# A change to a kernel

A Trainium2 kernel in Tile. Each change is traced through the code before it is run; then its result is given, and at the end why.

## The inputs

From the reference program:

~~~python
D_MODEL = 1024
BATCH = 1
SEQ = 1024
DEPTH = 1
GRID_W = 64
HEAD_DIM = 64
NA_HEADS = 8
NA_KH_MAX = 8
NA_KW = 16
NA_WIDTH = NA_HEADS * HEAD_DIM
SWA_Q_HEADS = 8
SWA_KV_HEADS = 2
SWA_WINDOW = 128
SWA_BLOCK = 128
SWA_Q_WIDTH = SWA_Q_HEADS * HEAD_DIM
SWA_KV_WIDTH = SWA_KV_HEADS * HEAD_DIM
ROPE_THETA = 500000.0
ROPE_DIM = HEAD_DIM // 4
D_FF = 4 * D_MODEL
IN_WIDTH = 3 * NA_WIDTH + SWA_Q_WIDTH + 2 * SWA_KV_WIDTH + 2 * D_MODEL
IN_SPLITS = [
    NA_WIDTH,
    2 * NA_WIDTH,
    3 * NA_WIDTH,
    3 * NA_WIDTH + SWA_Q_WIDTH,
    3 * NA_WIDTH + SWA_Q_WIDTH + SWA_KV_WIDTH,
    3 * NA_WIDTH + SWA_Q_WIDTH + 2 * SWA_KV_WIDTH,
    3 * NA_WIDTH + SWA_Q_WIDTH + 2 * SWA_KV_WIDTH + D_MODEL,
]
DEEPNORM_ALPHA = (2.0 * DEPTH) ** 0.25
DEEPNORM_BETA = (8.0 * DEPTH) ** -0.25
LN_EPS = 1e-5
MASK_VALUE = -1e30
kernel_name = "hybrid_natten_swa_gated_deepnorm_encoder"
_drawn_inputs = setup_inputs
def setup_inputs(seed: int = 0) -> dict:
    key = jax.random.key(seed)
    ks = jax.random.split(key, 24)
    f32 = jnp.float32
    beta = DEEPNORM_BETA
    def nrm(k, shape, scale):
        return jax.random.normal(k, shape, f32) * scale
    col_scale = jnp.concatenate([
        jnp.ones((2 * NA_WIDTH,), f32), jnp.full((NA_WIDTH,), beta, f32),
        jnp.ones((SWA_Q_WIDTH + SWA_KV_WIDTH,), f32), jnp.full((SWA_KV_WIDTH,), beta, f32),
        jnp.ones((2 * D_MODEL,), f32)])
    w_in = nrm(ks[1], (DEPTH, D_MODEL, IN_WIDTH), D_MODEL ** -0.5) * col_scale
    return {
        "x": jax.random.normal(ks[0], (BATCH, SEQ, D_MODEL), f32),
        "ln0_g": 1.0 + nrm(ks[2], (D_MODEL,), 0.05),
        "ln0_b": nrm(ks[3], (D_MODEL,), 0.02),
        "w_in": w_in,
        "b_in": nrm(ks[4], (DEPTH, IN_WIDTH), 0.02),
        "na_rpb": nrm(ks[5], (DEPTH, NA_HEADS, 2 * NA_KH_MAX - 1, 2 * NA_KW - 1), 0.1),
        "swa_sink": nrm(ks[6], (DEPTH, SWA_Q_HEADS), 0.5),
        "w_branch_na": nrm(ks[7], (DEPTH, NA_WIDTH, D_MODEL), NA_WIDTH ** -0.5 * beta),
        "w_branch_swa": nrm(ks[8], (DEPTH, SWA_Q_WIDTH, D_MODEL), SWA_Q_WIDTH ** -0.5 * beta),
        "w_out": nrm(ks[9], (DEPTH, D_MODEL, D_MODEL), D_MODEL ** -0.5 * beta),
        "b_out": nrm(ks[10], (DEPTH, D_MODEL), 0.02),
        "ln1_g": 1.0 + nrm(ks[11], (DEPTH, D_MODEL), 0.05),
        "ln1_b": nrm(ks[12], (DEPTH, D_MODEL), 0.02),
        "w_ff1": nrm(ks[13], (DEPTH, D_MODEL, D_FF), D_MODEL ** -0.5 * beta),
        "b_ff1": nrm(ks[14], (DEPTH, D_FF), 0.02),
        "w_ff2": nrm(ks[15], (DEPTH, D_FF, D_MODEL), D_FF ** -0.5 * beta),
        "b_ff2": nrm(ks[16], (DEPTH, D_MODEL), 0.02),
        "ln2_g": 1.0 + nrm(ks[17], (DEPTH, D_MODEL), 0.05),
        "ln2_b": nrm(ks[18], (DEPTH, D_MODEL), 0.02),
    }
def setup_inputs(seed=0):
    import zlib
    import numpy as np
    out = dict(_drawn_inputs(seed))
    spreads = {}
    factors = {'ln0_b': 2.981,
     'b_in': 8.0,
     'na_rpb': 8.0,
     'swa_sink': 8.0,
     'w_branch_na': 3.9,
     'w_branch_swa': 5.052,
     'w_out': 3.07,
     'b_out': 3.455,
     'ln1_b': 2.88,
     'b_ff1': 6.77,
     'b_ff2': 3.496,
     'ln2_b': 2.908}
    for name, (base, spread) in spreads.items():
        noise = np.random.default_rng([zlib.crc32(name.encode()), seed]).standard_normal(out[name].shape)
        drawn = base * np.exp(spread * noise) if base else spread * noise
        out[name] = __import__('jax').numpy.asarray(drawn.astype(out[name].dtype))
    for name, factor in factors.items():
        out[name] = (out[name] * factor).astype(out[name].dtype)
    return out
~~~

## The kernel

This version passes the check below. Lines that stand in the diff are not repeated here, as marked.

~~~python
import math
from contextlib import ExitStack
import numpy as np
import concourse.bass as bass
import concourse.tile as tile
from concourse import mybir
from concourse._compat import with_exitstack
F32 = mybir.dt.float32
F32R = mybir.dt.float32r
AF = mybir.ActivationFunctionType
ALU = mybir.AluOpType
P = 128
D = 1024
S = 1024
NK = D // P
GW = 64
ROWS = S // GW
NCG = 8
DFF = 4096
ALPHA = 2.0 ** 0.25
EPS = 1e-5
NEG = -1e30
C_QK = 0
C_V = 8
C_QB = 12
C_KB = 16
C_VB = 17
C_G = 18
# ... lines 29 to 35 stand in the diff
                  ident_d, masks_d, rope_d, out):
    nc = tc.nc
    PE, ACT, DVE, POOL = nc.tensor, nc.scalar, nc.vector, nc.gpsimd
    def b32(ap):
        return ap.bitcast(F32)
    cp = ctx.enter_context(tc.tile_pool(name="const", bufs=1))
    r3p = ctx.enter_context(tc.tile_pool(name="r3p", bufs=1))
    r1p = ctx.enter_context(tc.tile_pool(name="r1p", bufs=1))
    wp = ctx.enter_context(tc.tile_pool(name="wp", bufs=3))
    pp = ctx.enter_context(tc.tile_pool(name="pp", bufs=2, space=bass.MemoryType.PSUM))
    dp = ctx.enter_context(tc.tile_pool(name="dp", bufs=1, space=bass.MemoryType.DRAM))
    pstags = ("mm", "s", "t", "o")
    def psum(tag):
        return pp.tile([P, 512], F32, tag=tag, name=f"ps_{tag}")
    ident = cp.tile([P, P], F32, name="ident")
    nc.sync.dma_start(ident, ident_d)
    prm = cp.tile([P, N_PAR], F32, name="prm")
    nc.scalar.dma_start(prm, par)
    snk = cp.tile([P, 2, 8], F32, name="snk")
    nc.scalar.dma_start(snk[:, 0, :], sink.partition_broadcast(P))
    mhalf = cp.tile([P, 1], F32, name="mhalf")
# ... lines 57 to 64 stand in the diff
    def ln_stats(z, pool, tag):
        st = pool.tile([P, 2, 6], F32, tag=tag + "st", name="st", bufs=2)
        mv = pool.tile([P, 4], F32, tag=tag + "mv", name="mv", bufs=3)
        for i in range(2):
            DVE.bn_stats(out=st[:, i, :], in_=z[:, i * 512:(i + 1) * 512])
        DVE.bn_aggr(out=mv[:, 0:2], in_=st)
        DVE.tensor_scalar(out=mv[:, 2:3], in0=mv[:, 1:2], scalar1=EPS, scalar2=None, op0=ALU.add)
        POOL.tensor_tensor(out=mv[:, 3:4], in0=mv[:, 2:3], in1=mhalf, op=ALU.pow)
        return mv
    def load_w(srcs):
        raw = wp.tile([P, 8, P], F32, tag="raw", name="raw", bufs=2)
        for k0, nk, c0, ncol, src in srcs:
            nc.sync.dma_start(raw[:, k0:k0 + nk, c0:c0 + ncol], src.rearrange("(k p) c -> p k c", p=P))
        return split_w(raw)
    def split_w(raw):
        hi = wp.tile([P, 8, P], F32R, tag="whi", name="whi")
        lo = wp.tile([P, 8, P], F32R, tag="wlo", name="wlo")
        ACT.copy(hi, raw)
        DVE.tensor_tensor(out=lo, in0=raw, in1=b32(hi), op=ALU.subtract)
# ... lines 84 to 112 stand in the diff
        return hT[:, part, k, :].rearrange("p (g r c) -> p r g c", g=NCG, c=8)[:, half * 8:(half + 1) * 8]
    def gemm3(ps, w, act, nk=NK, k0=0, first=True, last=True):
        hi, lo = w
        for k in range(nk):
            f, l = first and k == 0, last and k == nk - 1
# ... lines 118 to 129 stand in the diff
            vt = ap.tile([P, 512], F32, tag="vt", name="vt", bufs=1)
            ACT.activation(vt, ps, AF.Identity, bias=bias, scale=1.0)
# ... lines 132 to 143 stand in the diff
                pns = []
                st = ap.tile([P, 8], F32, tag="st", name="st", bufs=4)
                sss = []
                for i in range(2):
                    j = 2 * t + i
                    c0, c1 = max(j - 1, 0), min(j + 2, 8)
                    n = (c1 - c0) * P
# ... lines 151 to 157 stand in the diff
                if sink_h is None:
                    DVE.tensor_scalar(out=st[:, 2:4], in0=st[:, 0:2], scalar1=-0.125, scalar2=None, op0=ALU.mult)
                else:
                    DVE.tensor_scalar(out=st[:, 2:4], in0=st[:, 0:2], scalar1=snk[:, 1, sink_h:sink_h + 1],
# ... lines 162 to 168 stand in the diff
                if sink_h is not None:
                    ACT.activation(st[:, 6:8], st[:, 2:4], AF.Exp, bias=snk[:, 0, sink_h:sink_h + 1], scale=1.0)
                    DVE.tensor_tensor(out=st[:, 4:6], in0=st[:, 4:6], in1=st[:, 6:8], op=ALU.add)
                DVE.reciprocal(out=st[:, 6:8], in_=st[:, 4:6])
                for i in range(2):
                    p, n, c0 = pns[i]
                    DVE.tensor_scalar(out=p[:, :n], in0=p[:, :n], scalar1=st[:, 6 + i:7 + i], scalar2=None,
                                      op0=ALU.mult)
                order = []
                for c in range(max(2 * t - 1, 0), min(2 * t + 3, 8)):
                    for i in range(2):
                        if abs(2 * t + i - c) <= 1:
                            order.append((c, i))
                pth = ap.tile([P, 6, P], F32R, tag="pth", name="pth")
                ptl = ap.tile([P, 6, P], F32R, tag="ptl", name="ptl")
                cut = 3 if order[0][0] == 2 * t - 1 else 2
                for a, b in ((0, cut), (cut, len(order))):
                    pt = psum("t")
                    for u in range(a, b):
                        c, i = order[u]
                        p, n, c0 = pns[i]
                        PE.transpose(pt[:, (u - a) * P:(u - a + 1) * P], p[:, (c - c0) * P:(c - c0 + 1) * P], ident)
                    w = (b - a) * P
                    pv = pt[:, :w].rearrange("p (u f) -> p u f", f=P)
                    ACT.copy(pth[:, a:b, :], pv)
                    DVE.tensor_tensor(out=ptl[:, a:b, :], in0=pv, in1=b32(pth[:, a:b, :]), op=ALU.subtract)
                runs = []
                for u, (c, i) in enumerate(order):
                    if runs and runs[-1][0] == c:
                        runs[-1][2] += 1
                    else:
                        runs.append([c, u, 1, i])
                runs.sort(key=lambda r: -r[2])
# ... lines 202 to 213 stand in the diff
        return v
    def na_qk(h):
        w = load_w([(0, 8, 0, 64, w_in[:, h * 64:(h + 1) * 64]),
                    (0, 8, 64, 64, w_in[:, 512 + h * 64:512 + (h + 1) * 64])])
        q = ap.tile([P, S], F32R, tag="q", name="q", bufs=3)
        kh = ap.tile([P, S], F32R, tag="kh", name="kh")
        kl = ap.tile([P, S], F32R, tag="kl", name="kl")
        bq, bk = prm[0:64, C_QK + h:C_QK + h + 1], prm[64:P, C_QK + h:C_QK + h + 1]
        for half in range(2):
            cs = slice(half * 512, (half + 1) * 512)
            ps = psum("mm")
            gemm3(ps, w, lambda part, k: h_perm(part, k, half))
            ACT.activation(q[0:64, cs], ps[0:64, :], AF.Identity, bias=bq, scale=1.0)
            ACT.activation(kh[64:P, cs], ps[64:P, :], AF.Identity, bias=bk, scale=1.0)
            ACT.activation(kh[0:64, cs], ps[64:P, :], AF.Identity, bias=bk, scale=1.0)
            DVE.scalar_tensor_tensor(out=q[64:P, cs], in0=ps[0:64, :], scalar=bq, in1=b32(q[0:64, cs]),
                                     op0=ALU.add, op1=ALU.subtract)
            DVE.scalar_tensor_tensor(out=kl[64:P, cs], in0=ps[64:P, :], scalar=bk, in1=b32(kh[64:P, cs]),
# ... lines 232 to 239 stand in the diff
            nc.sync.dma_start(tb[r * 8:(r + 1) * 8].rearrange("p a g c -> p a (g c)"),
                                e_d[h, :, 15 - r:31 - r, :])
        POOL.tensor_scalar(out=tb, in0=tb, scalar1=8.0, scalar2=None, op0=ALU.mult)
        bm = ap.tile([P, 896], F32, tag="x1", name="bm", bufs=1)
        for o, g0, n, m in ((0, 0, 3, mk[:, 0:384]), (384, 1, 2, mk[:, 384:640]), (640, 0, 2, mk[:, 384:640])):
            for g in range(n):
                POOL.tensor_tensor(
                    out=bm[:, o + g * P:o + (g + 1) * P].rearrange("p (a c) -> p a c", c=8),
                    in0=tb[:, :, g0 + g, :],
                    in1=m[:, g * P:(g + 1) * P].rearrange("p (a c) -> p a c", c=8), op=ALU.add)
# ... lines 250 to 265 stand in the diff
        cs = ap.tile([P, 2, 512], F32, tag="x1", name="cs", bufs=1)
        nc.scalar.dma_start(cs, rope_d[:, half])
        ACT.activation(qf, ps, AF.Identity, bias=bias, scale=1.0)
        DVE.stream_shuffle(qs, qf, SWAP)
        POOL.tensor_tensor(out=qf, in0=qf, in1=cs[:, 0, :], op=ALU.mult)
        DVE.tensor_tensor(out=qs, in0=qs, in1=cs[:, 1, :], op=ALU.mult)
        DVE.tensor_tensor(out=qf, in0=qf, in1=qs, op=ALU.add)
        return qf
    def swa_k():
        w = load_w([(0, 8, 0, P, w_in[:, 2048:2176])])
        khs = [ap.tile([P, S], F32R, tag="kh", name="kh") for _ in range(2)]
        kls = [ap.tile([P, S], F32R, tag="kl", name="kl") for _ in range(2)]
        for half in range(2):
            cs = slice(half * 512, (half + 1) * 512)
            ps = psum("mm")
            gemm3(ps, w, lambda part, k: h_nat(part, k, half))
            kf = rope(ps, prm[:, C_KB:C_KB + 1], half)
            for i in range(2):
                a, b = slice(i * 64, i * 64 + 64), slice(64 - i * 64, 128 - i * 64)
                DVE.tensor_copy(khs[i][a, cs], kf[a])
                DVE.tensor_copy(khs[i][b, cs], kf[a])
                DVE.tensor_tensor(out=kls[i][a, cs], in0=kf[a], in1=b32(khs[i][a, cs]), op=ALU.subtract)
                DVE.tensor_copy(kls[i][b, cs], b32(kls[i][a, cs]))
        return khs, kls
    def swa_q(hp):
        w = load_w([(0, 8, 0, P, w_in[:, 1536 + hp * P:1536 + (hp + 1) * P])])
        qs = [ap.tile([P, S], F32R, tag="q", name="q", bufs=3) for _ in range(2)]
        for half in range(2):
            cs = slice(half * 512, (half + 1) * 512)
            ps = psum("mm")
            gemm3(ps, w, lambda part, k: h_nat(part, k, half))
            qf = rope(ps, prm[:, C_QB + hp:C_QB + hp + 1], half)
            for i in range(2):
                a, b = slice(i * 64, i * 64 + 64), slice(64 - i * 64, 128 - i * 64)
                DVE.tensor_copy(qs[i][a, cs], qf[a])
# ... lines 301 to 320 stand in the diff
    mctx = ExitStack()
    mp = mctx.enter_context(tc.tile_pool(name="mp", bufs=2))
    for c in range(8):
        ACT.copy(oS[:, 0, c, :], oT[:, c, :])
        DVE.tensor_tensor(out=oS[:, 1, c, :], in0=oT[:, c, :], in1=b32(oS[:, 0, c, :]), op=ALU.subtract)
    mx = r3p.tile([P, 8, S], F32, tag="r3", name="mx")
    def o_na(part, k, half):
        return oS[:, part, k, half * 512:(half + 1) * 512]
    def o_swa(part, k, half):
# ... lines 330 to 346 stand in the diff
            DVE.tensor_tensor(out=sg[half], in0=pa, in1=sg[half], op=ALU.mult)
            pb = psum("o")
            gemm3(pb, wb, lambda part, k: o_swa(part, k, half), nk=4, k0=4)
            DVE.tensor_tensor(out=sg[2 + half], in0=pb, in1=sg[2 + half], op=ALU.mult)
            POOL.tensor_tensor(out=mx[:, f, half * 512:(half + 1) * 512], in0=sg[half], in1=sg[2 + half], op=ALU.add)
    mctx.close()
    wo = r1p.tile([P, 2, NK, D], F32R, tag="r1", name="wo")
    for k in range(NK):
        raw = wp.tile([P, D], F32, tag="raw", name="raw", bufs=2)
        nc.sync.dma_start(raw, w_out[k * P:(k + 1) * P, :])
        ACT.copy(wo[:, 0, k, :], raw)
# ... lines 358 to 402 stand in the diff
    acc = r3p.tile([P, NCG, D], F32, tag="r3", name="acc")
    fw = r1p.tile([P, 16, D], F32R, tag="r1", name="fw")
    ra = fp.tile([P, D], F32, name="ra")
    rb = fp.tile([P, D], F32, name="rb")
    rc = fp.tile([P, D], F32, name="rc")
    nfc = DFF // P
    def h1(part, k, half):
        return h1T[:, part, k, half * 512:(half + 1) * 512]
    def ff1(c):
        raw = wp.tile([P, 8, P], F32, tag="raw", name="raw", bufs=2)
        nc.sync.dma_start(raw, w_ff1[:, c * P:(c + 1) * P].rearrange("(k p) c -> p k c", p=P))
        s0 = 2 * (c % 4)
        hi = fw[:, s0, :].rearrange("p (k c) -> p k c", k=8)
# ... lines 416 to 423 stand in the diff
            gemm3(ps, (hi, lo), lambda part, k: h1(part, k, half))
            u = fp.tile([P, 512], F32, tag="u", name="u", bufs=1)
            ACT.activation(u, ps, AF.Relu, bias=prm[:, C_F1 + c:C_F1 + c + 1], scale=1.0)
            DVE.tensor_tensor(out=u, in0=u, in1=u, op=ALU.mult)
            ACT.copy(uh[:, cs], u)
            DVE.tensor_tensor(out=ul[:, cs], in0=u, in1=b32(uh[:, cs]), op=ALU.subtract)
        return uh, ul
    def ff2w(c):
        raw = wp.tile([P, D], F32, tag="raw", name="raw", bufs=2)
        nc.sync.dma_start(raw, w_ff2[c * P:(c + 1) * P, :])
        s0 = 8 + 2 * (c % 4)
        ACT.copy(fw[:, s0, :], raw)
        DVE.tensor_tensor(out=fw[:, s0 + 1, :], in0=raw, in1=b32(fw[:, s0, :]), op=ALU.subtract)
# ... lines 437 to 487 stand in the diff
    rs = np.clip(r - 4, 0, 8)
    row_ok = (r[None, :] >= rs[:, None]) & (r[None, :] < rs[:, None] + 8)
    inner = []
    for g in range(3):
        d = 8 * (g - 1) + c[None, :] - c[:, None]
        inner.append(row_ok & (d >= -8) & (d <= 7))
    edge = [row_ok, row_ok]
    band = []
    i = np.arange(128)
    for g in range(3):
        d = 128 * (g - 1) + i[None, :] - i[:, None]
        band.append(np.abs(d) <= 128)
    ok = np.concatenate(inner + edge + band, axis=1)
    return np.where(ok, np.float32(0.0), np.float32(NEG)).astype(np.float32)
def _rope():
    rd = 16
    f = np.float32
    inv = np.power(f(500000.0), (-np.arange(0, rd, 2, dtype=f) / f(rd)).astype(f)).astype(f)
    ang = (np.arange(S, dtype=f)[:, None] * inv[None, :]).astype(f)
    cos, sin = np.cos(ang).astype(f), np.sin(ang).astype(f)
    t = np.zeros((128, 2, S), f)
    t[:, 0, :] = 1.0
    for h in (0, 64):
        for d in range(8):
            t[h + d, 0] = cos[:, d]
            t[h + 8 + d, 0] = cos[:, d]
            t[h + d, 1] = -sin[:, d]
            t[h + 8 + d, 1] = sin[:, d]
    return np.ascontiguousarray(t.reshape(128, 2, 2, 512).transpose(0, 2, 1, 3))
def kernel(**inputs):
    import concourse.bacc as _bacc
    from concourse.bass_utils import run_bass_kernel_spmd as _run
    a = {k: np.ascontiguousarray(np.asarray(v)) for k, v in inputs.items()}
    b_in = a["b_in"][0]
    qk = np.concatenate([b_in[0:512].reshape(8, 64).T, b_in[512:1024].reshape(8, 64).T], axis=0)
    par = np.concatenate([
        qk,
        b_in[1024:1536].reshape(4, 128).T,
        b_in[1536:2048].reshape(4, 128).T,
        b_in[2048:2176].reshape(1, 128).T,
        b_in[2176:2304].reshape(1, 128).T,
        b_in[2304:4352].reshape(16, 128).T,
# ... lines 530 to 535 stand in the diff
    rpbp = np.pad(a["na_rpb"][0], ((0, 0), (8, 8), (0, 0)))
    arrays = {
        "x": a["x"][0].reshape(ROWS, NCG, 8, D).transpose(1, 0, 2, 3).reshape(S, D), "w_in": a["w_in"][0], "w_na": a["w_branch_na"][0], "w_swa": a["w_branch_swa"][0],
        "w_out": a["w_out"][0], "w_ff1": a["w_ff1"][0], "w_ff2": a["w_ff2"][0],
        "par": par, "rows": rows, "rpbp": rpbp, "sink": a["swa_sink"][0],
        "ident": np.eye(128, dtype=np.float32), "masks": _masks(), "rope": _rope(),
    }
    arrays = {f"in_{k}": np.ascontiguousarray(v) for k, v in arrays.items()}
    nc = _bacc.Bacc("TRN2", target_bir_lowering=False, num_devices=1)
# ... lines 545 to 551 stand in the diff
    return np.ascontiguousarray(y).reshape(1, S, D)
~~~

## The check

Each version is built for the chip and then run in the instruction-level simulator with its race detector on. The run must end, and the outputs must be finite and agree with the reference within bounds. A version can fail by a data race, a semaphore race, a deadlock, NaN or inf, wrong values, a read of memory that it has not written, or a refusal by the build. The simulator fills memory that was never written with NaN and refuses most reads of bytes that still belong to an earlier tile. Tile gives a tile its slot at its first write; tiles of one tag take their slots in the order in which the code first writes them, while other ready work may be reordered; a deadlock over slots is found when the kernel is built. The race detector takes semaphore waits and drains, with what follows from them, as order. Queue order serves between TensorE's matmuls and transposes, except in the row-tile case below; on another engine it does not order a compute instruction's write after an earlier compute instruction's read, whatever the distance. It also counts as data races, when nothing orders them, two engines on one PSUM bank and 32-partition quadrant, reads included; two matmuls from different row tiles of one tiling mode into one bank and quadrant; and two Pool instructions in which different Q7 cores both read or both write the same 16 partitions, the cores being counted from each operand's start partition. A wait on an engine's compute instruction covers its earlier compute instructions. Most reads of SBUF or PSUM bytes last written under another tensor's name are refused, padding included.

## Change 1, to the kernel above

~~~diff
--- before.py
+++ after.py
@@ -29,7 +29,12 @@
 C_F1 = 34
 C_G1 = 66
 C_B1 = 74
-N_PAR = 82
+C_G0 = 82
+C_B0 = 90
+N_PAR = 98
+N_AHEAD = 2
+PRIO = 2000
+TC = {}
 SWAP = [(i + 8) % 16 if i < 16 else i for i in range(32)]
 @with_exitstack
 def encoder_block(ctx, tc, x, w_in, w_na, w_swa, w_out, w_ff1, w_ff2, par, rows, rpbp, sink,
@@ -57,8 +62,9 @@
     POOL.memset(mhalf, -0.5)
     def row_bc(i):
         return rows[i].partition_broadcast(P)
-    h0_d = dp.tile([NCG, P, D], F32, name="h0_d")
-    xn_d = dp.tile([NCG, P, D], F32, name="xn_d")
+    xn0_d = dp.tile([NCG, P, D], F32, name="xn0_d")
+    xn1_d = dp.tile([NCG, P, D], F32, name="xn1_d")
+    sg_d = dp.tile([N_AHEAD, 2, 2, P, 512], F32, name="sg_d")
     e_d = dp.tile([8, 8, 31, 24], F32, name="e_d")
     xv = x.rearrange("(g t) d -> g t d", g=NCG)
     ov = out.rearrange("(g t) d -> g t d", g=NCG)
@@ -84,29 +90,26 @@
         return hi, lo
     hT = r1p.tile([P, 2, NK, S], F32R, tag="r1", name="hT")
     ln = r3p.tile([P, 8, D], F32, tag="r3", name="ln")
-    for i in range(2):
-        nc.scalar.dma_start(ln[:, i, :], row_bc(i))
-    for g in range(NCG):
-        z = ln[:, 2 + g % 6, :]
-        nc.sync.dma_start(z, xv[g])
-        mv = ln_stats(z, cp, "l0")
+    actx = ExitStack()
+    ap = actx.enter_context(tc.tile_pool(name="ap", bufs=2))
+    def normalise(z, mv):
         DVE.tensor_scalar(out=mv[:, 2:3], in0=mv[:, 0:1], scalar1=mv[:, 3:4], scalar2=-1.0,
                           op0=ALU.mult, op1=ALU.mult)
         ACT.activation(z, z, AF.Identity, bias=mv[:, 2:3], scale=mv[:, 3:4])
-        DVE.tensor_tensor(out=z, in0=z, in1=ln[:, 0, :], op=ALU.mult)
-        POOL.tensor_tensor(out=z, in0=z, in1=ln[:, 1, :], op=ALU.add)
-        for q in range(2):
+    def ln0_half(half):
+        for g in range(half * 4, half * 4 + 4):
+            nc.sync.dma_start(ln[:, g, :], xv[g])
+            normalise(ln[:, g, :], ln_stats(ln[:, g, :], cp, "l0"))
+        cs = slice(half * 512, (half + 1) * 512)
+        for k in range(NK):
             ps = psum("t")
-            for k in range(4):
-                PE.transpose(ps[:, k * P:(k + 1) * P], z[:, (q * 4 + k) * P:(q * 4 + k + 1) * P], ident)
-            pv = ps.rearrange("p (k t) -> p k t", k=4)
-            hh = hT[:, 0, q * 4:q * 4 + 4, g * P:(g + 1) * P]
-            ACT.copy(hh, pv)
-            DVE.tensor_tensor(out=hT[:, 1, q * 4:q * 4 + 4, g * P:(g + 1) * P], in0=pv, in1=b32(hh),
-                              op=ALU.subtract)
-        nc.scalar.dma_start(h0_d[g], z)
-    for c in range(8):
-        nc.sync.dma_start(e_d[:, c, :, :], rpbp[:, :, 7 - c:31 - c])
+            for g in range(4):
+                PE.transpose(ps[:, g * P:(g + 1) * P], ln[:, half * 4 + g, k * P:(k + 1) * P], ident)
+            t = ap.tile([P, 512], F32, tag=("vt", "x2")[k % 2], name="t", bufs=1)
+            ACT.activation(t, ps, AF.Identity, bias=prm[:, C_B0 + k:C_B0 + k + 1], scale=prm[:, C_G0 + k:C_G0 + k + 1])
+            DVE.tensor_copy(hT[:, 0, k, cs], t)
+            (POOL if k % 2 else DVE).tensor_tensor(out=hT[:, 1, k, cs], in0=t, in1=b32(hT[:, 0, k, cs]),
+                                                   op=ALU.subtract)
     def h_perm(part, k, half):
         return hT[:, part, k, half * 512:(half + 1) * 512]
     def h_nat(part, k, half):
@@ -118,12 +121,8 @@
             PE.matmul(ps, hi[:, k0 + k, :], act(0, k), start=f, stop=False)
             PE.matmul(ps, hi[:, k0 + k, :], act(1, k), start=False, stop=False)
             PE.matmul(ps, lo[:, k0 + k, :], act(0, k), start=False, stop=l)
-    oT = r3p.tile([P, 8, S], F32, tag="r3", name="oT")
-    actx = ExitStack()
-    ap = actx.enter_context(tc.tile_pool(name="ap", bufs=2))
     def project_v(w, bias, hsel):
-        vh = ap.tile([P, 8, P], F32R, tag="vh", name="vh")
-        vl = ap.tile([P, 8, P], F32R, tag="vl", name="vl")
+        vv = ap.tile([P, 8, 2, 2, 64], F32R, tag="vv", name="vv")
         for half in range(2):
             ps = psum("mm")
             gemm3(ps, w, lambda part, k: hsel(part, k, half))
@@ -132,12 +131,12 @@
             pt = psum("t")
             for i in range(4):
                 PE.transpose(pt[:, i * P:(i + 1) * P], vt[:, i * P:(i + 1) * P], ident)
-            pv = pt.rearrange("p (g f) -> p g f", g=4)
-            hh = vh[:, half * 4:half * 4 + 4, :]
+            pv = pt.rearrange("p (g h f) -> p g h f", g=4, h=2)
+            hh = vv[:, half * 4:half * 4 + 4, :, 0, :]
             ACT.copy(hh, pv)
-            DVE.tensor_tensor(out=vl[:, half * 4:half * 4 + 4, :], in0=pv, in1=b32(hh), op=ALU.subtract)
-        return vh, vl
-    def attend(q, kh, kl, vh, vl, vc, bias_of, sink_h, o_chunk, o_row):
+            DVE.tensor_tensor(out=vv[:, half * 4:half * 4 + 4, :, 1, :], in0=pv, in1=b32(hh), op=ALU.subtract)
+        return vv
+    def attend(q, kh, kl, vv, vi, bias_of, sink_h, o_chunk, o_row):
         for hf in range(2):
             po = psum("o")
             for t in (2 * hf, 2 * hf + 1):
@@ -151,7 +150,7 @@
                     ps = psum("s")
                     PE.matmul(ps[:, :n], q[:, j * P:(j + 1) * P], kh[:, c0 * P:c1 * P], start=True, stop=False)
                     PE.matmul(ps[:, :n], q[:, j * P:(j + 1) * P], kl[:, c0 * P:c1 * P], start=False, stop=True)
-                    ss = ap.tile([P, 384], F32, tag="ss", name="ss", bufs=3)
+                    ss = ap.tile([P, 384], F32, tag="ss", name="ss", bufs=6)
                     DVE.tensor_tensor_reduce(out=ss[:, :n], in0=ps[:, :n], in1=bias_of(j), scale=1.0, scalar=NEG,
                                              op0=ALU.add, op1=ALU.max, accum_out=st[:, i:i + 1])
                     sss.append((ss, n, c0))
@@ -162,7 +161,7 @@
                                       scalar2=-0.125, op0=ALU.max, op1=ALU.mult)
                 for i in range(2):
                     ss, n, c0 = sss[i]
-                    p = ap.tile([P, 384], F32, tag="p", name="p", bufs=4)
+                    p = ss
                     ACT.activation(p[:, :n], ss[:, :n], AF.Exp, bias=st[:, 2 + i:3 + i], scale=0.125,
                                    accum_out=st[:, 4 + i:5 + i])
                     pns.append((p, n, c0))
@@ -202,12 +201,17 @@
                 cols = (t - 2 * hf) * 256
                 nmm = 0
                 for c, u, w, i in runs:
-                    dst = po[0:64, cols + i * P:cols + (i + w) * P]
-                    for a, b in ((vh, pth), (vl, pth), (vh, ptl)):
-                        PE.matmul(dst, a[:, c, vc:vc + 64], b[:, u:u + w, :].rearrange("p u f -> p (u f)"),
-                                  start=(nmm == 0), stop=(nmm == 3 * len(runs) - 1))
-                        nmm += 1
-            ACT.copy(oT[o_row:o_row + 64, o_chunk, hf * 512:(hf + 1) * 512], po[0:64, :])
+                    cc = slice(cols + i * P, cols + (i + w) * P)
+                    vs = vv[:, c, vi, :, :].rearrange("p a f -> p (a f)")
+                    main = (po[:, cc], vs, pth[:, u:u + w, :].rearrange("p u f -> p (u f)"))
+                    corr = (po[0:64, cc], vs[:, 0:64], ptl[:, u:u + w, :].rearrange("p u f -> p (u f)"))
+                    nmm += 1
+                    lastrun = nmm == len(runs)
+                    for m in ((corr, main) if lastrun else (main, corr)):
+                        PE.matmul(*m, start=(nmm == 1 and m is main), stop=(lastrun and m is main))
+            oo = oT[o_row:o_row + 64, o_chunk, hf * 512:(hf + 1) * 512]
+            ACT.copy(oo, po[64:P, :])
+            DVE.tensor_tensor(out=oo, in0=po[0:64, :], in1=oo, op=ALU.add)
     def na_inputs(hp):
         wv = load_w([(0, 8, 0, P, w_in[:, 1024 + hp * P:1024 + (hp + 1) * P])])
         v = project_v(wv, prm[:, C_V + hp:C_V + hp + 1], h_perm)
@@ -232,8 +236,8 @@
                                      op0=ALU.add, op1=ALU.subtract)
             DVE.tensor_copy(kl[0:64, cs], b32(kl[64:P, cs]))
         return q, kh, kl
-    mk = ap.tile([P, 1024], F32, tag="mk", name="mk", bufs=1)
-    nc.scalar.dma_start(mk, masks_d)
+    mk = ap.tile([P, 640], F32, tag="mk", name="mk", bufs=1)
+    nc.scalar.dma_start(mk, masks_d[:, 0:640])
     def na_bias(h):
         tb = ap.tile([P, 16, 3, 8], F32, tag="x2", name="tb", bufs=1)
         for r in range(16):
@@ -250,16 +254,24 @@
         def bias_of(j):
             return bm[:, 384:640] if j == 0 else bm[:, 640:896] if j == 7 else bm[:, 0:384]
         return bias_of
+    ln0_half(0)
+    ln0_half(1)
     v = na_inputs(0)
     qk = na_qk(0)
+    for g in range(NCG):
+        nc.scalar.dma_start(xn0_d[g], ln[:, g, :])
+    for c in range(8):
+        nc.sync.dma_start(e_d[:, c, :, :], rpbp[:, :, 7 - c:31 - c])
+    oT = r3p.tile([P, 8, S], F32, tag="r3", name="oT")
     for h in range(8):
-        vh, vl = v
         bias_of = na_bias(h)
-        attend(*qk, vh, vl, (h % 2) * 64, bias_of, None, h // 2, (h % 2) * 64)
+        cur = qk, v
         if h % 2 == 1 and h < 7:
             v = na_inputs(h // 2 + 1)
         if h < 7:
             qk = na_qk(h + 1)
+        with tc.high_priority(offset=PRIO):
+            attend(*cur[0], cur[1], h % 2, bias_of, None, h // 2, (h % 2) * 64)
     def rope(ps, bias, half):
         qf = ap.tile([P, 512], F32, tag="x2", name="qf", bufs=1)
         qs = ap.tile([P, 512], F32, tag="vt", name="qs", bufs=1)
@@ -301,20 +313,35 @@
                 DVE.tensor_tensor(out=qs[i][b, cs], in0=qf[a], in1=b32(qs[i][a, cs]), op=ALU.subtract)
         return qs
     DVE.tensor_scalar(out=snk[:, 1, :], in0=snk[:, 0, :], scalar1=8.0, scalar2=None, op0=ALU.mult)
+    bd = ap.tile([P, 384], F32, tag="mk", name="bd", bufs=1)
+    nc.scalar.dma_start(bd, masks_d[:, 640:1024])
     def band(j):
-        return mk[:, 768:1024] if j == 0 else mk[:, 640:896] if j == 7 else mk[:, 640:1024]
+        return bd[:, 128:384] if j == 0 else bd[:, 0:256] if j == 7 else bd
+    def load_gate(gi, f):
+        return load_w([(0, 8, 0, P, w_in[:, 2304 + gi * D + f * P:2304 + gi * D + (f + 1) * P])])
+    def gate_ahead(i):
+        f, gi = i // 2, i % 2
+        w = load_gate(gi, f)
+        for half in range(2):
+            ps = psum("mm")
+            gemm3(ps, w, lambda part, k: h_perm(part, k, half))
+            s_ = ap.tile([P, 512], F32, tag="sg", name="sa", bufs=1)
+            ACT.activation(s_, ps, AF.Identity, bias=prm[:, C_G + gi * 8 + f:C_G + gi * 8 + f + 1], scale=1.0)
+            nc.sync.dma_start(sg_d[f, gi, half], s_)
     khs, kls = swa_k()
     wv = load_w([(0, 8, 0, P, w_in[:, 2176:2304])])
-    vh, vl = project_v(wv, prm[:, C_VB:C_VB + 1], h_nat)
+    vv = project_v(wv, prm[:, C_VB:C_VB + 1], h_nat)
     qs = swa_q(0)
     for hp in range(4):
         cur = qs
+        if hp < 3:
+            qs = swa_q(hp + 1)
+        gate_ahead(hp)
         for i in range(2):
             h = 2 * hp + i
             kv = h // 4
-            attend(cur[i], khs[kv], kls[kv], vh, vl, kv * 64, band, h, 4 + hp, i * 64)
-        if hp < 3:
-            qs = swa_q(hp + 1)
+            with tc.high_priority(offset=PRIO):
+                attend(cur[i], khs[kv], kls[kv], vv, kv, band, h, 4 + hp, i * 64)
     actx.close()
     r2p = ctx.enter_context(tc.tile_pool(name="r2p", bufs=1))
     oS = r2p.tile([P, 2, 8, S], F32R, tag="r2", name="oS")
@@ -330,17 +357,20 @@
         return oS[:, part, 4 + k, :].rearrange("p (r g c) -> p g r c", g=NCG, c=8)[:, half * 4:half * 4 + 4]
     for f in range(8):
         fs = slice(f * P, (f + 1) * P)
-        wga = load_w([(0, 8, 0, P, w_in[:, 2304 + f * P:2304 + (f + 1) * P])])
-        wgb = load_w([(0, 8, 0, P, w_in[:, 3328 + f * P:3328 + (f + 1) * P])])
         wb = load_w([(0, 4, 0, P, w_na[:, fs]), (4, 4, 0, P, w_swa[:, fs])])
         sg = []
-        for gi, w in enumerate((wga, wgb)):
+        for gi in range(2):
+            w = load_gate(gi, f) if f >= N_AHEAD else None
             for half in range(2):
+                s_ = mp.tile([P, 512], F32, tag=f"sg{gi}", name="sg")
+                sg.append(s_)
+                if w is None:
+                    nc.sync.dma_start(s_, sg_d[f, gi, half])
+                    ACT.activation(s_, s_, AF.Sigmoid)
+                    continue
                 ps = psum(pstags[gi])
                 gemm3(ps, w, lambda part, k: h_perm(part, k, half))
-                s_ = mp.tile([P, 512], F32, tag=f"sg{gi}", name="sg")
                 ACT.activation(s_, ps, AF.Sigmoid, bias=prm[:, C_G + gi * 8 + f:C_G + gi * 8 + f + 1], scale=1.0)
-                sg.append(s_)
         for half in range(2):
             pa = psum("t")
             gemm3(pa, wb, lambda part, k: o_na(part, k, half), nk=4)
@@ -358,45 +388,53 @@
         DVE.tensor_tensor(out=wo[:, 1, k, :], in0=raw, in1=b32(wo[:, 0, k, :]), op=ALU.subtract)
     h1T = r2p.tile([P, 2, NK, S], F32R, tag="r2", name="h1T")
     octx = ExitStack()
-    op_ = octx.enter_context(tc.tile_pool(name="op", bufs=2))
-    bo = op_.tile([P, D], F32, name="bo", bufs=1)
-    nc.scalar.dma_start(bo, row_bc(2))
-    for g in range(NCG):
-        z = op_.tile([P, D], F32, tag="z", name="z")
-        nc.sync.dma_start(z, h0_d[g])
-        mh = wp.tile([P, 8, P], F32R, tag="whi", name="mh")
-        ml = wp.tile([P, 8, P], F32R, tag="wlo", name="ml")
-        src = mx[:, :, g * P:(g + 1) * P]
-        ACT.copy(mh, src)
-        DVE.tensor_tensor(out=ml, in0=src, in1=b32(mh), op=ALU.subtract)
-        for n in range(2):
-            ps = psum(pstags[2 * (g % 2) + n])
-            ns = slice(n * 512, (n + 1) * 512)
-            for k in range(NK):
-                PE.matmul(ps, mh[:, k, :], wo[:, 0, k, ns], start=(k == 0), stop=False)
-                PE.matmul(ps, mh[:, k, :], wo[:, 1, k, ns], start=False, stop=False)
-                PE.matmul(ps, ml[:, k, :], wo[:, 0, k, ns], start=False, stop=(k == NK - 1))
-            DVE.scalar_tensor_tensor(out=z[:, ns], in0=z[:, ns], scalar=ALPHA, in1=ps, op0=ALU.mult, op1=ALU.add)
-            POOL.tensor_tensor(out=z[:, ns], in0=z[:, ns], in1=bo[:, ns], op=ALU.add)
-        mv = ln_stats(z, cp, "l0")
-        DVE.tensor_scalar(out=z, in0=z, scalar1=mv[:, 0:1], scalar2=mv[:, 3:4],
-                          op0=ALU.subtract, op1=ALU.mult)
-        nc.scalar.dma_start(xn_d[g], z)
-        for q in range(2):
-            ps = psum(pstags[2 * (g % 2) + q])
-            ht = op_.tile([P, 4, P], F32, tag="ht", name="ht", bufs=1)
-            for k in range(4):
-                kk = q * 4 + k
-                PE.transpose(ps[:, k * P:(k + 1) * P], z[:, kk * P:(kk + 1) * P], ident)
-            for k in range(4):
-                kk = q * 4 + k
-                DVE.tensor_scalar(out=ht[:, k, :], in0=ps[:, k * P:(k + 1) * P],
-                                  scalar1=prm[:, C_G1 + kk:C_G1 + kk + 1], scalar2=prm[:, C_B1 + kk:C_B1 + kk + 1],
-                                  op0=ALU.mult, op1=ALU.add)
-            hh = h1T[:, 0, q * 4:q * 4 + 4, g * P:(g + 1) * P]
-            ACT.copy(hh, ht)
-            DVE.tensor_tensor(out=h1T[:, 1, q * 4:q * 4 + 4, g * P:(g + 1) * P], in0=ht, in1=b32(hh),
-                              op=ALU.subtract)
+    op_ = octx.enter_context(tc.tile_pool(name="op", bufs=3))
+    r0 = wp.tile([P, D], F32, tag="raw", name="r0", bufs=2)
+    nc.scalar.dma_start(r0, row_bc(0))
+    r1 = wp.tile([P, D], F32, tag="raw", name="r1", bufs=2)
+    nc.scalar.dma_start(r1, row_bc(1))
+    r2 = op_.tile([P, D], F32, tag="z", name="r2")
+    nc.scalar.dma_start(r2, row_bc(2))
+    DVE.tensor_scalar(out=r0, in0=r0, scalar1=ALPHA, scalar2=None, op0=ALU.mult)
+    DVE.scalar_tensor_tensor(out=r1, in0=r1, scalar=ALPHA, in1=r2, op0=ALU.mult, op1=ALU.add)
+    for gp in range(4):
+        zs = []
+        for g in (2 * gp, 2 * gp + 1):
+            z = op_.tile([P, D], F32, tag="z", name="z")
+            zs.append(z)
+            nc.sync.dma_start(z, xn0_d[g])
+            POOL.tensor_tensor(out=z, in0=z, in1=r0, op=ALU.mult)
+            POOL.tensor_tensor(out=z, in0=z, in1=r1, op=ALU.add)
+            mh = wp.tile([P, 8, P], F32R, tag="whi", name="mh")
+            ml = wp.tile([P, 8, P], F32R, tag="wlo", name="ml")
+            src = mx[:, :, g * P:(g + 1) * P]
+            ACT.copy(mh, src)
+            DVE.tensor_tensor(out=ml, in0=src, in1=b32(mh), op=ALU.subtract)
+            for n in range(2):
+                ps = psum(pstags[n])
+                ns = slice(n * 512, (n + 1) * 512)
+                for k in range(NK):
+                    PE.matmul(ps, mh[:, k, :], wo[:, 0, k, ns], start=(k == 0), stop=False)
+                    PE.matmul(ps, mh[:, k, :], wo[:, 1, k, ns], start=False, stop=False)
+                    PE.matmul(ps, ml[:, k, :], wo[:, 0, k, ns], start=False, stop=(k == NK - 1))
+                DVE.tensor_tensor(out=z[:, ns], in0=ps, in1=z[:, ns], op=ALU.add)
+            normalise(z, ln_stats(z, cp, "l0"))
+            nc.scalar.dma_start(xn1_d[g], z)
+        ts_ = slice(gp * 256, (gp + 1) * 256)
+        for q in range(4):
+            ps = psum(("t", "o")[q % 2])
+            for k in range(2):
+                for i in range(2):
+                    kk = 2 * q + k
+                    PE.transpose(ps[:, (2 * k + i) * P:(2 * k + i + 1) * P], zs[i][:, kk * P:(kk + 1) * P], ident)
+            t = op_.tile([P, 2, 256], F32, tag="t", name="t", bufs=1)
+            for k in range(2):
+                kk = 2 * q + k
+                ACT.activation(t[:, k, :], ps[:, k * 256:(k + 1) * 256], AF.Identity,
+                               bias=prm[:, C_B1 + kk:C_B1 + kk + 1], scale=prm[:, C_G1 + kk:C_G1 + kk + 1])
+            hh = h1T[:, 0, 2 * q:2 * q + 2, ts_]
+            DVE.tensor_copy(hh, t)
+            DVE.tensor_tensor(out=h1T[:, 1, 2 * q:2 * q + 2, ts_], in0=t, in1=b32(hh), op=ALU.subtract)
     octx.close()
     fctx = ctx
     fp = fctx.enter_context(tc.tile_pool(name="fp", bufs=1))
@@ -416,8 +454,12 @@
         lo = fw[:, s0 + 1, :].rearrange("p (k c) -> p k c", k=8)
         ACT.copy(hi, raw)
         DVE.tensor_tensor(out=lo, in0=raw, in1=b32(hi), op=ALU.subtract)
-        uh = wp.tile([P, S], F32R, tag="whi", name="uh")
-        ul = wp.tile([P, S], F32R, tag="wlo", name="ul")
+        if c < nfc - 2:
+            uh = wp.tile([P, S], F32R, tag="whi", name="uh")
+            ul = wp.tile([P, S], F32R, tag="wlo", name="ul")
+        else:
+            s1 = 4 * (c - nfc + 2) // 2
+            uh, ul = fw[:, s1, :], fw[:, s1 + 1, :]
         for half in range(2):
             cs = slice(half * 512, (half + 1) * 512)
             ps = psum("mm")
@@ -437,51 +479,53 @@
         return fw[:, s0, :], fw[:, s0 + 1, :]
     for i, t in enumerate((ra, rb, rc)):
         nc.scalar.dma_start(t, row_bc(3 + i))
-    POOL.tensor_scalar(out=ra, in0=ra, scalar1=ALPHA, scalar2=None, op0=ALU.mult)
-    POOL.tensor_scalar(out=rb, in0=rb, scalar1=ALPHA, scalar2=None, op0=ALU.mult)
-    POOL.tensor_tensor(out=rb, in0=rb, in1=rc, op=ALU.add)
+    DVE.tensor_scalar(out=ra, in0=ra, scalar1=ALPHA, scalar2=None, op0=ALU.mult)
+    DVE.scalar_tensor_tensor(out=rb, in0=rb, scalar=ALPHA, in1=rc, op0=ALU.mult, op1=ALU.add)
     def acc_init(g):
-        nc.scalar.dma_start(acc[:, g, :], xn_d[g])
-        POOL.tensor_tensor(out=acc[:, g, :], in0=acc[:, g, :], in1=ra, op=ALU.mult)
+        nc.scalar.dma_start(acc[:, g, :], xn1_d[g])
+        DVE.tensor_tensor(out=acc[:, g, :], in0=acc[:, g, :], in1=ra, op=ALU.mult)
         POOL.tensor_tensor(out=acc[:, g, :], in0=acc[:, g, :], in1=rb, op=ALU.add)
     def finish(g):
         z = acc[:, g, :]
         mv = ln_stats(z, cp, "l0")
         DVE.tensor_scalar(out=mv[:, 2:3], in0=mv[:, 0:1], scalar1=mv[:, 3:4], scalar2=-1.0,
                           op0=ALU.mult, op1=ALU.mult)
-        ACT.activation(z, z, AF.Identity, bias=mv[:, 2:3], scale=mv[:, 3:4])
-        DVE.tensor_tensor(out=z, in0=z, in1=ra, op=ALU.mult)
-        POOL.tensor_tensor(out=z, in0=z, in1=rb, op=ALU.add)
-        nc.sync.dma_start(ov[g], z)
-    us = {0: ff1(0), 1: ff1(1)}
-    for g in range(NCG):
-        acc_init(g)
-    nb = nfc // 2
-    cnt = 0
-    for b in range(nb):
-        ws = [ff2w(2 * b), ff2w(2 * b + 1)]
-        if 2 * b + 2 < nfc:
-            us[2 * b + 2] = ff1(2 * b + 2)
-        if b == nb - 1:
-            for i, t in enumerate((ra, rb)):
-                nc.scalar.dma_start(t, row_bc(6 + i))
+        for n in range(2):
+            zn = z[:, n * 512:(n + 1) * 512]
+            rn = slice(n * 512, (n + 1) * 512)
+            ACT.activation(zn, zn, AF.Identity, bias=mv[:, 2:3], scale=mv[:, 3:4])
+            DVE.tensor_tensor(out=zn, in0=zn, in1=ra[:, rn], op=ALU.mult)
+            (DVE if g == NCG - 1 and n == 0 else POOL).tensor_tensor(out=zn, in0=zn, in1=rb[:, rn], op=ALU.add)
+            nc.sync.dma_start(ov[g][:, rn], zn)
+    def ff2(cs, ws, last):
         for g in range(NCG):
             gs = slice(g * P, (g + 1) * P)
             for n in range(2):
                 ns = slice(n * 512, (n + 1) * 512)
-                ps = psum(("s", "t", "o")[cnt % 3])
-                cnt += 1
-                for i in range(2):
-                    uh, ul = us[2 * b + i]
+                ps = psum(("s", "t", "o")[(2 * g + n) % 3])
+                for i, c in enumerate(cs):
+                    uh, ul = us[c]
                     wh, wl = ws[i]
                     PE.matmul(ps, uh[:, gs], wh[:, ns], start=(i == 0), stop=False)
                     PE.matmul(ps, uh[:, gs], wl[:, ns], start=False, stop=False)
-                    PE.matmul(ps, ul[:, gs], wh[:, ns], start=False, stop=(i == 1))
+                    PE.matmul(ps, ul[:, gs], wh[:, ns], start=False, stop=(i == len(cs) - 1))
                 DVE.tensor_tensor(out=acc[:, g, ns], in0=ps, in1=acc[:, g, ns], op=ALU.add)
-            if b == nb - 1:
+            if last:
                 finish(g)
-        if 2 * b + 3 < nfc:
-            us[2 * b + 3] = ff1(2 * b + 3)
+    us = {0: ff1(0), 1: ff1(1)}
+    for g in range(NCG):
+        acc_init(g)
+    for c in range(0, nfc - 4, 2):
+        ws = [ff2w(c), ff2w(c + 1)]
+        us[c + 2] = ff1(c + 2)
+        ff2((c, c + 1), ws, False)
+        us[c + 3] = ff1(c + 3)
+    c = nfc - 4
+    us[c + 2], us[c + 3] = ff1(c + 2), ff1(c + 3)
+    ws = [ff2w(c + i) for i in range(4)]
+    for i, t in enumerate((ra, rb)):
+        nc.scalar.dma_start(t, row_bc(6 + i))
+    ff2(range(c, c + 4), ws, True)
 def _masks():
     r = np.arange(128) // 8
     c = np.arange(128) % 8
@@ -530,6 +574,8 @@
         a["b_ff1"][0].reshape(32, 128).T,
         a["ln1_g"][0].reshape(8, 128).T,
         a["ln1_b"][0].reshape(8, 128).T,
+        a["ln0_g"].reshape(8, 128).T,
+        a["ln0_b"].reshape(8, 128).T,
     ], axis=1)
     rows = np.stack([a["ln0_g"], a["ln0_b"], a["b_out"][0], a["ln1_g"][0], a["ln1_b"][0], a["b_ff2"][0],
                      a["ln2_g"][0], a["ln2_b"][0]])
@@ -545,7 +591,7 @@
     args = [nc.dram_tensor(n, v.shape, mybir.dt.from_np(v.dtype), kind="ExternalInput").ap()
             for n, v in arrays.items()]
     o = nc.dram_tensor("out_0", (S, D), F32, kind="ExternalOutput").ap()
-    with tile.TileContext(nc) as tc:
+    with tile.TileContext(nc, **TC) as tc:
         encoder_block(tc, *args, o)
     r = _run(nc, [arrays], core_ids=[0])
     y = r.results[0]["out_0"].reshape(NCG, ROWS, 8, D).transpose(1, 0, 2, 3)
~~~

### Trace

1. Hunks in order.
- Constants: `N_PAR = 98`, `C_G0`, `C_B0`, `PRIO`.
- DRAM: `xn0_d`, `xn1_d`, `sg_d`.
- LN0 becomes `ln0_half`; affine after the transpose; `ap` opens earlier; `t` uses tags "vt", "x2".
- `oT` moves; `vh`, `vl` merge into `vv` (tag "vv", 2 slots).
- `ss` gets 6 slots; `p = ss`.
- PV matmuls: `main` on 128 partitions, `corr` on 64; ACT plus DVE evacuation of "o".
- `mk` shrinks to 640 columns; NA loop projects ahead of `attend`.
- SWA: `bd` on tag "mk", `gate_ahead` (tag "sg"), `swa_q(hp + 1)` moves before `attend`.
- Gate loop reloads `sg_d` for `f < 2`.
- Output projection in pairs; `r0`, `r1` on "raw", `r2` on "z" (3 slots).
- `ff1`: last two `u` live in `fw`; `ff2` closes with four chunks.
- Host: two more parameter blocks.

2. `par` columns: 8+4+4+1+1+16 = 34, +32 = 66, +8 = 74, +8 = 82, +8 = 90, +8 = 98. This equals `N_PAR`; `ln0_g` lands at 82 and `ln0_b` at 90.

3. `ln0_half`: `ln[:, g, :]` is loaded for g = 0..7 before its reads. After the transpose the partition is feature `k*128+p`, matching `prm[:, C_G0 + k]`. `hT` column `half*512 + g*128 + token` equals the old `g * P` layout. The `POOL` subtract reads `t` and `hT` in SBUF, all starting at partition 0. Each `t` is released after its subtract, so single slots rotate.

4. Does `oT` get the one "r3" slot? `ln` is released after `dma_start(xn0_d[g], ln[:, g, :])`, which depends only on `normalise`. The first `oT` write, in `attend` for h = 0, waits on that and nothing circular. `e_d` is written before `na_bias(0)` in the code.

5. NA loop, tag "q" (3 slots): trip h holds q(h) and q(h+1), two tiles. "kh", "kl" (2 slots): k(h+1) is written while k(h) is read; k(h+2) takes the slot of k(h), released by `attend(h)`, which is earlier in the code. "vv": at h = 1 v0 and v1 are live; at h = 3, v2 needs v0, last read by `attend(1)`. All fit. `bm` ("x1") of h+1 waits only on the scores of `attend(h)`.

6. SWA loop, tag "q": `qs = [ap.tile(..., tag="q", bufs=3) for _ in range(2)]`. Call the tiles of `swa_q(0)` A0, A1 and those of `swa_q(1)` B0, B1. Trip hp = 0 now writes B0 and B1 before either `attend`. A0, A1, B0 take the three slots once NA's q5..q7 are released. B1's first write is `DVE.tensor_copy(qs[i][a, cs], qf[a])` at half 0, i = 1, and needs a fourth slot. It must wait for the release of A0, whose last reader is the score matmul of `attend(cur[0])` at hf = 1, t = 3.

7. Does `attend(A0)` depend on anything behind that blocked write? Its tags:
- "s", "o" (PSUM), "ss", "st", "pth", "ptl": used only by `attend` here, and `attend(A0)` is the next user.
- "t": `rope`, `swa_q` and `gate_ahead` never call `psum("t")`.
- Data: A0, `khs`, `kls`, `vv`, `bd`, `snk`, all written earlier. `bd` needs `mk` released, whose last reader is `na_bias(7)`.

What is blocked behind B1: `qf` ("x2", 1 slot) stays live, so half 1 of `rope` waits, holding an "mm" bank; `gate_ahead(0)` takes the other "mm" bank, and its `s_` uses "sg". None of these tags appears in `attend`. Ready work may be reordered, so `attend(A0)` runs, A0 is released, B1 is written. The order of first writes in "q" stays A0, A1, B0, B1.

8. Next trips. hp = 1: C0 needs A1, released by `attend(A1)` of trip 0; C1 needs B0, released by `attend(B0)`, which needs `swa_q(1)` complete, and step 7 completes it. hp = 2 repeats this; hp = 3 allocates no q. The suspected cycle does not close.

9. PV accumulation. t = 0: order (0,0),(0,1),(1,0),(1,1),(2,1); runs of width 2, 2, 1. t = 1: runs sorted (2,w2),(3,w2),(1,w1),(4,w1). The first `main` has `start=True`, writes `po[:, cc]` over 256 columns and all four quadrants. The Trainium skill, "PSUM — Partial Sum Buffer", states that the first matmul clears the bits of the whole bank on the written quadrants, data untouched. At t = 1 this clears bits over the columns of t = 0, whose group has ended. Later `main` and `corr` land on columns already set and add. `vs` is (hi 64, lo 64), so rows 0:64 hold vh·pth + vh·ptl and rows 64:128 hold vl·pth. All matmuls contract over 128 rows, one row tile.

10. Evacuation: `ACT.copy(oo, po[64:P, :])` reads quadrants 2-3, the DVE add reads quadrants 0-1 and is ordered by its read of `oo`. It has one PSUM input and one SBUF input. With `o_row = 64` the starts differ across memories; the Trainium skill, "VectorE: DVE Perf Modes", limits the start-partition refusal to SBUF inputs. In-place `Exp` on `ss` is elementwise; two `ss` per trip fit six slots. `band`: 768−640 = 128, and 0:256, both matching the old slices.

11. Space in attention, KiB per partition. Fixed: r3 32, r1 64, wp 8+12+12 = 32, cp about 1.5: 129.5. `ap`: q 12, kh 8, kl 8, vv 16, vt 2, x2 2, x1 4, mk 2.5, ss 9, pth 6, ptl 6, sg 2, st 0.125: 77.6. The old sum has mk 4, ss 4.5, p 6, no sg: 76.6. In bytes: `ap` 79,488; r3, r1, wp 131,072; cp 512+416+64+32+128+96 = 1,248; total 211,808 against about 212,992. It fits by about 1.1 KiB. Output phase: 128 + r2 64 + z 12 + t 2 + cp = 207.2 KiB, 212,216 bytes; the old `op` also took 4+8+2 = 14 KiB, so no growth.

12. Gates: `gate_ahead(0..3)` writes f = 0,1, gi = 0,1, with bias; the reload applies `Sigmoid` only. Both halves per "sg{gi}" fit two slots.

13. Output projection: z = xn0·αg + (αb + b_out) + ps, as before. "z": `r2` is released after the `r1` update; pairs then use two of three slots, and the next pair's second tile waits on transposes earlier in the code. `r0`, `r1` hold both "raw" slots until g = 7; the following `raw` belongs to `ff1(0)`, which nothing in this loop needs. Transpose slot `2k+i` gives `ps[:, k*256:]` tokens of groups 2gp, 2gp+1, matching `ts_`.

14. FFN tail. nfc = 32. `s1 = 4 * (c - 30) // 2` gives 0 for c = 30 and 2 for c = 31. Those `fw` slots held W1 of c = 28, 29, already consumed; c = 30, 31 read their own weights from slots 4-7. u28, u29 take two of three "whi" slots. `ff2w(28..31)` fills slots 8, 10, 12, 14; slots 12, 14 were read by `ff2((26, 27))` earlier, on the same tile, so tracked. In-loop rotation of "whi" is three deep: u(c+3) follows `ff2(c, c+1)`. `ra`, `rb` reload after `acc_init`.

15. Weighing. No fault follows from the printed lines. The riskiest new access is B1's first write, wanting a fourth "q" slot; it is closed because `attend` shares no tag with `swa_q` other than reading A0, so A0 is released. Next is the space margin. The forecast is a pass.

Verdict before the run: it passes the check (chance of passing: 66 in 100).

### Result

The version passed the check.

## Why change 1 passed

A near version read memory that it had not written, or went out of bounds:

~~~text
RuntimeError: Attempt to read data for sbuf tensor hT_84 (id: 10) accessed memory that's uninitialized
~~~

From that version to this one (the hunks that bear on the fault; 6 others are left out):

~~~diff
--- before.py
+++ after.py
@@ -253,6 +256,6 @@
         return bias_of
     ln0_half(0)
+    ln0_half(1)
     v = na_inputs(0)
-    ln0_half(1)
     qk = na_qk(0)
     for g in range(NCG):
~~~

The place that could most easily break is the first read of `hT` outside `ln0_half`, into which this change moves its writes. Each call writes only `cs = slice(half * 512, (half + 1) * 512)`, for k = 0..7 and both parts. The first reader outside `ln0_half` is `na_inputs(0)`, through `project_v`, whose loop `for half in range(2)` reads `h_perm(part, k, half)`, that is both column ranges 0:512 and 512:1024.

The deciding rule comes from the code order and the message. Tile derives dependencies from each tile's access history as the code is traced, so a write placed after a read does not feed that read; the simulator refuses a matmul's read of unwritten bytes.

The passing order is `ln0_half(0)`, `ln0_half(1)`, `v = na_inputs(0)`, so all 1024 columns are written first. The near version put `ln0_half(1)` after `v = na_inputs(0)`. Its half = 1 `gemm3` then read `hT[:, 0, k, 512:1024]` before any write, which matches "Attempt to read data for sbuf tensor hT_84 (id: 10) accessed memory that's uninitialized". The message names the tensor, not the instruction; in the printed order that `gemm3` is the only reader of `hT` columns that are not yet written. On a chip it would read stale bytes (not run). In the kernel before the change the whole LN0 loop stood ahead of every projection.

The trace in hindsight. No step decided it by the real risk: step 3 checked the layout of `hT` but never that `ln0_half(1)` precedes `v = na_inputs(0)`, and step 15 named the fourth "q" slot as riskiest. Step 11 is false in two numbers. The old `ap` sum is 77.6 − (2.5 + 9 + 2) + (4 + 4.5 + 6) = 78.6 KiB, not 76.6, so the change shrinks `ap` by 1 KiB. The output phase takes 206 × 1024 + 1,248 = 212,192 bytes, not 212,216. Steps 6 to 8 hold: the build found no slot cycle. Step 11 also rested on an approximate limit; the build settles that the space fits. Step 10's in-place `Exp` and evacuation doubts are settled for the build and the simulator only.

To carry over. When the writes of a tile are split into per-half calls and moved among their consumers, list the columns each call writes and confirm that every call stands, in code order, before the first reader whose loop covers those columns.
